# A change to a kernel

A Trainium2 kernel in raw Bass. Each change is traced through the code before it is run; then its result is given, and at the end why.

## The inputs

From the reference program:

~~~python
D_MODEL = 1024
BATCH = 1
SEQ = 512
DEPTH = 1
CHUNK = 64
N_MEM = 256
EPS = 1e-6
A_HEADS = 16
A_KV_HEADS = 2
A_HEAD_DIM = 64
A_GROUP = A_HEADS // A_KV_HEADS
WINDOW = 128
WIN_CHUNKS = WINDOW // CHUNK
KEY_SPAN = WIN_CHUNKS * CHUNK
REL_BUCKETS = 32
REL_MAX_DIST = WINDOW
X_HEADS = 4
X_HEAD_DIM = 128
POOL_WINDOWS = (2, 4, 8, 16)
POOL_GROUPS = len(POOL_WINDOWS)
POOL_GROUP_DIM = 128
POOL_WIDTH = POOL_GROUPS * POOL_GROUP_DIM
N_BRANCH = 3
D_FF = -(-8 * D_MODEL // 768) * 256
A_Q = A_HEADS * A_HEAD_DIM
A_KV = A_KV_HEADS * A_HEAD_DIM
X_Q = X_HEADS * X_HEAD_DIM
IN_COLS = A_Q + 2 * A_KV + X_Q + POOL_WIDTH + N_BRANCH * D_MODEL
kernel_name = "hybrid_swa_sink_pool_memxattn_block"
_drawn_inputs = setup_inputs
def setup_inputs(seed: int = 0) -> dict:
    key = jax.random.key(seed)
    ks = jax.random.split(key, 24)
    f32 = jnp.float32
    def nrm(k, shape, fan_in):
        return jax.random.normal(k, shape, f32) * (fan_in ** -0.5)
    def gain(k, shape):
        return jnp.ones(shape, f32) + 0.02 * jax.random.normal(k, shape, f32)
    L = DEPTH
    return {
        "x": jax.random.normal(ks[0], (BATCH, SEQ, D_MODEL), f32),
        "mem": jax.random.normal(ks[1], (BATCH, N_MEM, D_MODEL), f32),
        "norm_mix_pre": gain(ks[2], (L, D_MODEL)),
        "norm_mix_post": gain(ks[3], (L, D_MODEL)),
        "norm_mem": gain(ks[4], (L, D_MODEL)),
        "w_in": nrm(ks[5], (L, D_MODEL, IN_COLS), D_MODEL),
        "rel_bias": 0.1 * jax.random.normal(ks[6], (REL_BUCKETS, A_HEADS), f32),
        "attn_sinks": 0.5 * jax.random.normal(ks[7], (L, A_HEADS), f32),
        "w_mem_kv": nrm(ks[8], (L, D_MODEL, 2 * X_Q), D_MODEL),
        "w_pool_map": nrm(ks[9], (L, POOL_GROUPS, POOL_GROUP_DIM, POOL_GROUP_DIM), POOL_GROUP_DIM),
        "pool_scale": gain(ks[10], (L, POOL_WIDTH)),
        "w_branch_a": nrm(ks[11], (L, A_Q, D_MODEL), A_Q),
        "w_branch_x": nrm(ks[12], (L, X_Q, D_MODEL), X_Q),
        "w_branch_p": nrm(ks[13], (L, POOL_WIDTH, D_MODEL), POOL_WIDTH),
        "w_out": nrm(ks[14], (L, D_MODEL, D_MODEL), D_MODEL),
        "norm_ffn_pre": gain(ks[15], (L, D_MODEL)),
        "norm_ffn_post": gain(ks[16], (L, D_MODEL)),
        "w_ffn_gate": nrm(ks[17], (L, D_MODEL, D_FF), D_MODEL),
        "w_ffn_up": nrm(ks[18], (L, D_MODEL, D_FF), D_MODEL),
        "w_ffn_down": nrm(ks[19], (L, D_FF, D_MODEL), D_FF),
    }
def setup_inputs(seed=0):
    import zlib
    import numpy as np
    out = dict(_drawn_inputs(seed))
    spreads = {}
    factors = {'norm_mix_pre': 3.073,
     'norm_mix_post': 3.653,
     'norm_mem': 8.0,
     'rel_bias': 14.997,
     'attn_sinks': 64.0,
     'pool_scale': 9.841,
     'norm_ffn_pre': 3.447,
     'norm_ffn_post': 51.976}
    for name, (base, spread) in spreads.items():
        noise = np.random.default_rng([zlib.crc32(name.encode()), seed]).standard_normal(out[name].shape)
        drawn = base * np.exp(spread * noise) if base else spread * noise
        out[name] = __import__('jax').numpy.asarray(drawn.astype(out[name].dtype))
    for name, factor in factors.items():
        out[name] = (out[name] * factor).astype(out[name].dtype)
    return out
~~~

## The kernel

This version passes the check below. Parts that the changes do not touch are left out, as marked.

~~~python
import math
from contextlib import ExitStack
import numpy as np
import concourse.bass as bass
from concourse import mybir
F32 = mybir.dt.float32
F32R = mybir.dt.float32r
BF16 = mybir.dt.bfloat16
ALU = mybir.AluOpType
ACT = mybir.ActivationFunctionType
AX_X = mybir.AxisListType.X
P = 128
SEQ, D, N_MEM = 512, 1024, 256
TT, MT, KT = SEQ // P, N_MEM // P, D // P
# ... lines 15 to 18 left out
X_HEADS = 4
POOL_WINDOWS = (2, 4, 8, 16)
PAD = 16
D_FF = 2816
FT = D_FF // P
EPS = 1e-6
# ... lines 25 to 32 left out
A_UNITS = GROUPS * NC_
# ... lines 34 to 38 left out
TAIL = 8
# ... lines 40 to 65 left out
    for c, at in ((1, n - 2), (0, n - 6)):
# ... lines 67 to 71 left out
def encoder_block(nc, x, mem, g_mix_pre, g_mix_post, g_mem, w_in, rel_bias, sinks, w_mem_kv, w_pool_map,
# ... lines 73 to 79 left out
    at_stream = {g: n for n, g in enumerate(stream)}
# ... lines 81 to 86 left out
    def ap(t, offset, pattern):
        return bass.AP(t.tensor, t.offset + offset, pattern)
    def row_bcast(v, n=D):
        return ap(v, 0, [[0, P], [1, n]])
    BASE = 16512
    def sb(name, kb, shape, dt=F32):
        return nc.alloc_sbuf_tensor_at(name, shape, dt, offset=BASE + int(kb * KB))
    raw = [sb(f"raw{i}", 8 * i, [P, 2, 1024]) for i in range(2)]
    narrow_at = [16, 24, 32, 196]
    w_hi = [sb(f"w_hi{i}", a, [P, 8, P], F32R) for i, a in enumerate(narrow_at)]
# ... lines 97 to 102 stand in the diff
    bias = sb("bias", 104.5, [P, GROUPS, 4, KEYS])
    mv = sb("mv", 108.5, [P, MT, X_HEADS, P])
# ... lines 105 to 107 left out
    vT = sb("vT", 118.5, [P, CHUNK + SEQ])
    mrg_hi, mrg_lo = sb("mrg_hi", 96, [P, KT, SEQ], F32R), sb("mrg_lo", 112, [P, KT, SEQ], F32R)
    oa_hi, oa_lo = sb("oa_hi", 128, [P, 8, SEQ], F32R), sb("oa_lo", 144, [P, 8, SEQ], F32R)
# ... lines 111 to 119 stand in the diff
    rel_row = sb("rel_row", 180, [A_HEADS, 192])
    bias_back = sb("bias_back", 184, [P, GROUPS, 4, KEYS])
# ... lines 122 to 125 left out
    part = sb("part", 200, [P, SEQ])
    out_at = [40, 48, 56, 64, 72, 80, 88, 196]
    wo_hi = [sb(f"wo_hi{k}", a, [P, D], F32R) for k, a in enumerate(out_at)]
    wo_lo = [sb(f"wo_lo{k}", a + 4, [P, D], F32R) for k, a in enumerate(out_at)]
# ... lines 130 to 137 stand in the diff
    down_at = [188, 16, 24, 32, 196, 148, 156, 164, 172]
    ND = len(down_at)
    wd_hi = [sb(f"wd_hi{k}", a, [P, D], F32R) for k, a in enumerate(down_at)]
    wd_lo = [sb(f"wd_lo{k}", a + 4, [P, D], F32R) for k, a in enumerate(down_at)]
# ... lines 142 to 159 stand in the diff
    neg_max = [small(f"neg_max{i}", [P, 4]) for i in range(2)]
    sink_gap = [small(f"sink_gap{i}", [P, 4]) for i in range(2)]
    row_sum = [small(f"row_sum{i}", [P, 4]) for i in range(2)]
    denom = [small(f"denom{i}", [P, 4]) for i in range(2)]
    inv_denom = [small(f"inv_denom{i}", [P, 4]) for i in range(2)]
# ... lines 165 to 170 stand in the diff
            return pair[i // 2][:, i % 2, :]
        def row_banks(t):
            return pair[PAIR_OF[t]][:, :, :].rearrange("p a b -> p (a b)")
        def row_bank(t, h):
            return bk(2 * PAIR_OF[t] + h)
        scores = pair[2]
        def sem(name):
            return ctx.enter_context(nc.semaphore(name))
        raw_in = [sem(f"raw_in{i}") for i in range(2)]
        mem_loaded = [sem(f"mem_loaded{i}") for i in range(MT)]
        x_loaded = [sem(f"x_loaded{i}") for i in range(TT)]
        x_again = [sem(f"x_again{i}") for i in range(TT)]
# ... lines 183 to 201 stand in the diff
        w_mem_v = w_mem_kv.rearrange("(k p) n -> p k n", p=P)
        gate_v, up_v = (w.rearrange("(k p) n -> p k n", p=P) for w in (w_gate, w_up))
# ... lines 204 to 239 left out
        def wait_split_free(eng, s):
            kind, n = stream[s]
            if kind == "step" and n >= 3:
                eng.wait_ge(tile_full, step_end[n - 3])
            elif kind == "out" and n < 4:
                eng.wait_ge(tile_full, tile_no[("gate", 23)] + 1)
            elif kind == "out":
                eng.wait_ge(tile_full, len(tiles))
                eng.wait_ge(mrg_split, KT)
            elif kind == "ffn" and n < 3:
                eng.wait_ge(tile_full, len(tiles))
            elif kind == "ffn" and n == 3:
                eng.wait_ge(out_full, TT)
# ... lines 253 to 259 stand in the diff
                eng.wait_ge(ffn_full, 2 * FT)
            elif kind == "down":
                eng.wait_ge(down_used, n - ND + 1)
        def split_hi(eng, s):
            if s % 2 == 0:
                eng.wait_ge(raw_in[s // 2 % 2], 32 * (s // 4 + 1))
            wait_split_free(eng, s)
            eng.activation(split_at(s)[0], raw_view(s), ACT.Copy).then_inc(weights_hi, 1)
        def split_lo(eng, s):
            eng.wait_ge(weights_hi, s + 1)
            hi, lo = split_at(s)
            eng.tensor_tensor(lo, raw_view(s), hi.bitcast(F32), ALU.subtract).then_inc(weights_split, 1)
# ... lines 272 to 277 left out
        def o_at(u, hi):
            kind, a, b = unit_of(u)
            if kind == "a":
                return (oa_hi if hi else oa_lo)[:, 4 * a:4 * a + 4, CHUNK * b:CHUNK * b + CHUNK]
            return (ox_hi if hi else ox_lo)[:, a, 2 * P * b:2 * P * b + 2 * P]
# ... lines 283 to 291 stand in the diff
        E_MEM, E_X = 2 * MT, 2 * MT + 2 * TT
        E_MV, E_V = E_X + 2, E_X + 4
        block = ctx.enter_context(nc.Block())
        @block.sync
        def _(sp):
            chunks = len(stream) // 2
            def load_chunk(c):
                if c >= 2:
                    sp.wait_ge(weights_split, 2 * c - 2)
                for h, src in enumerate(chunk_halves(stream[2 * c])):
                    dst = raw[c % 2][:, h, :]
                    if len(src.shape) == 3:
                        dst = dst.rearrange("p (k n) -> p k n", k=4)
                    sp.dma_start(dst, src).then_inc(raw_in[c % 2], 16)
# ... lines 306 to 315 stand in the diff
            for half in range(2):
                for g in range(GROUPS):
                    for pr in range(4):
                        head = 8 * g + 4 * (pr % 2) + pr // 2 + 2 * half
                        sp.dma_start(bias_back[64 * half:64 * half + 64, g, pr, :],
# ... lines 321 to 345 stand in the diff
            pool.wait_ge(pool_chain, 1)
            pool.affine_select(out=ident[:, :], in_=ident[:, :], compare_op=ALU.not_equal, fill=1.0, base=0,
                               pattern=[[-1, P]], channel_multiplier=1).then_inc(consts_ready, 1)
            pool.memset(k_dup[:, :, 0:CHUNK], 0.0).then_inc(pads_ready, 1)
            pool.memset(vT[:, 0:CHUNK], 0.0).then_inc(pads_ready, 1)
            pool.wait_ge(consts_ready, PAD + 2)
            chain = [1]
            def link(ins):
                chain[0] += 1
# ... lines 355 to 362 stand in the diff
                inverse_rms(n)
            pool.wait_ge(rows_turned, E_V)
            for i in range(4):
                pool.memset(pooled[i][:, 0:PAD], 0.0).then_inc(pads_ready, 1)
            pool.wait_ge(pads_ready, 6)
            for g, w in enumerate(POOL_WINDOWS):
                src = pooled[g % 2]
# ... lines 370 to 380 left out
                pool.tensor_tensor(diff[:, PAD:], diff[:, PAD:], src[:, PAD:], ALU.subtract).then_inc(pool_diff_ready, 1)
            for n in range(NORM_MIX, NORM_MIX + 3 * TT):
                inverse_rms(n)
        def diff_at(g):
# ... lines 385 to 404 stand in the diff
                    act.wait_ge(o_full, u)
                act.activation(probsT[:, :, :], as4(bk(6)), ACT.Copy).then_inc(probsT_ready, 1)
            def exps(u):
# ... lines 408 to 410 left out
                if kind == "a":
                    for i in range(4):
                        act.activation(pr[:, i, :], pr[:, i, :], ACT.Exp, bias=neg_max[u % 2][:, i:i + 1],
                                       accum_out=row_sum[u % 2][:, i:i + 1])
                    act.activation(sink_gap[u % 2][:, :], sink_gap[u % 2][:, :], ACT.Exp).then_inc(exps_done, 1)
                else:
                    act.wait_ge(probs_turned, u - 1)
                    flat = pr[:, :, :].rearrange("p (t m) k -> p t (m k)", t=2)
                    for i in range(2):
                        ins = act.activation(flat[:, i, :], scores[:, i, 0:N_MEM], ACT.Exp,
                                             bias=neg_max[u % 2][:, i:i + 1], scale=X_SCALE,
                                             accum_out=row_sum[u % 2][:, i:i + 1])
# ... lines 423 to 426 left out
            def take(t):
                kind, i = t
                n = tile_no[t]
                src = bk(n % 4)
                act.wait_ge(tile_full, n + 1)
                if kind == "mem":
                    dst = mk[:, i, :] if i < X_HEADS else mvT[:, i - X_HEADS, :]
# ... lines 434 to 448 left out
                elif kind == "pin":
# ... lines 450 to 452 left out
                    act.activation(pooled[i % 2][:, PAD:], src, ACT.Copy).then_inc(tile_copied, 1)
                elif kind == "gate":
                    if i >= 12:
                        act.wait_ge(mrg_split, 2 * (i // 6) - 2)
                    act.activation(gates[:, i % 12, :], src, ACT.Copy).then_inc(tile_copied, 1)
                elif kind == "map":
                    act.activation(op_hi[:, i, :], src, ACT.Copy, scale=scale_p[:, i:i + 1]).then_inc(map_hi_done, 1)
# ... lines 460 to 465 left out
            def merged_hi(j):
                act.wait_ge(mixed_ready, j + 1)
# ... lines 468 to 484 stand in the diff
                    merged_hi(steps[s - 2][0][1])
                while done < stream_upto(s):
                    split_hi(act, done)
# ... lines 488 to 500 left out
                    sigmoids(steps[s][0][1])
            for j in (KT - 2, KT - 1):
# ... lines 503 to 511 stand in the diff
                done += 1
            for t in range(TT):
# ... lines 514 to 522 stand in the diff
            split_hi(act, done)
            done += 1
            h2_hi(TT - 1)
            for e in range(2 * FT):
# ... lines 527 to 530 left out
                if i < 2:
                    if f >= 1:
                        act.wait_ge(prod_ready, 2 * f - 1 + i)
                    act.activation(silu[i][:, :], bk(i), ACT.Silu).then_inc(silu_ready, 1)
                else:
                    n = 2 * f + i - 2
                    act.wait_ge(prod_ready, n + 1)
                    act.activation(f_hi[:, n, :], prod[i - 2][:, :], ACT.Copy).then_inc(f_hi_done, 1)
            while done < len(stream):
# ... lines 540 to 547 stand in the diff
            def link(ins):
# ... lines 549 to 559 stand in the diff
                ins = dve.tensor_copy(rel_row[:, a:b], relT[:, bucket:bucket + 1].to_broadcast([A_HEADS, b - a]))
# ... lines 561 to 574 stand in the diff
                dve.wait_ge(scores_full, u + 1)
                if kind == "a":
                    if u == 0:
# ... lines 578 to 581 left out
                        dve.wait_ge(smalls_loaded, 16 * 4)
                    if u >= 2:
                        dve.wait_ge(probs_turned, u - 1)
                    dve.scalar_tensor_tensor(out=pr[:, :, :].rearrange("p (a b) k -> p a b k", a=2),
# ... lines 586 to 588 left out
                                             op0=ALU.mult, op1=ALU.add).then_inc(scores_read, 1)
# ... lines 590 to 622 left out
            def merge(t):
# ... lines 624 to 631 left out
                dst = mixed[j % 2] if kind == "a" else part
                dve.tensor_tensor(dst[:, :], bk(n % 4), gate, ALU.mult).then_inc(tile_merged, 1)
                dve.wait_ge(tile_merged, merged_no[t])
                if kind != "a":
                    ins = dve.tensor_tensor(mixed[j % 2][:, :], mixed[j % 2][:, :], part[:, :], ALU.add)
# ... lines 637 to 640 left out
            def merged_lo(j):
                dve.wait_ge(mrg_hi_done, j + 1)
# ... lines 643 to 655 stand in the diff
                if 0 <= u - 2 < UNITS:
                    o_lo(u - 2)
# ... lines 658 to 661 left out
                while done < stream_upto(s):
# ... lines 663 to 669 stand in the diff
                            map_lo(t[1])
# ... lines 671 to 676 stand in the diff
                    for e in range(E_X, E_V):
                        dve.wait_ge(rows_turned, e + 1)
                        if e < E_MV:
                            dst = mv[:, e - E_X, :, :]
                        else:
                            dst = v_c[:, 4 * (e - E_MV):4 * (e - E_MV) + 4, :]
                        dve.tensor_copy(dst, as4(bk(4 + e % 4))).then_inc(turned_split, 1)
                if 0 <= u < UNITS:
                    normalise(u)
            for t in steps[NS - 1]:
# ... lines 687 to 703 stand in the diff
                done += 1
            dve.wait_ge(gain_loaded["post"], 16)
# ... lines 706 to 725 stand in the diff
                dve.wait_ge(ffn_full, e + 1)
                if i >= 2:
                    n = 2 * f + i - 2
                    dve.wait_ge(silu_ready, n + 1)
                    dve.tensor_tensor(prod[i - 2][:, :], silu[i - 2][:, :], bk(i), ALU.mult).then_inc(prod_ready, 1)
                split_lo(dve, done)
                done += 1
                if i >= 2:
                    dve.wait_ge(f_hi_done, n + 1)
                    dve.tensor_tensor(f_lo[:, n, :], prod[i - 2][:, :], f_hi[:, n, :].bitcast(F32), ALU.subtract)\
                       .then_inc(f_split, 1)
                    dve.wait_ge(f_split, n + 1)
            while done < len(stream):
                split_lo(dve, done)
# ... lines 740 to 746 stand in the diff
                pairs = [(whi, xhi), (whi, xlo), (wlo, xhi)]
                if swap:
                    pairs = [(xhi, whi), (xhi, wlo), (xlo, whi)]
# ... lines 750 to 761 stand in the diff
                dst = bk(n % 4)
# ... lines 763 to 768 left out
                if kind == "map":
                    pe.wait_ge(pool_diff_ready, i + 1)
                    pe.matmul(dst, w_map[:, i, :], diff_at(i)[:, PAD:], start=True, stop=True).then_inc(tile_full, 1)
                    return
                whi, wlo = w_hi[s % 3], w_lo[s % 3]
                pe.wait_ge(weights_split, at_stream[("step", s)] + 1)
                if kind == "mem":
                    xhi, xlo, dst = memT_hi, memT_lo, dst[:, 0:N_MEM]
# ... lines 777 to 798 left out
            def unit_scores(u):
# ... lines 800 to 804 left out
                if kind == "a":
                    pe.wait_ge(tile_copied, copied_no[("q", 4 * a + 3)])
                    for pr in range(4):
                        lo = 64 * (pr // 2)
# ... lines 809 to 811 left out
                else:
                    pe.wait_ge(tile_copied, copied_no[("qx", a)])
                    for i in range(2):
                        at = P * (2 * b + i)
                        ins = pe.matmul(scores[:, i, 0:N_MEM], qx[:, a, at:at + P], mk[:, a, :], start=True, stop=True)
                ins.then_inc(scores_full, 1)
            def unit_turn(u):
# ... lines 819 to 821 left out
                for i in range(4):
                    dst = i if u < A_UNITS else 2 * (i % 2) + i // 2
                    ins = pe.transpose(bk(6)[:, P * dst:P * dst + P], probs[u % 2][:, i, :], ident[:, :])
                ins.then_inc(probs_turned, 1)
            def unit_out(u):
# ... lines 827 to 830 left out
                if kind == "a":
                    for half in range(2):
                        ins = pe.matmul(bk(7)[64 * half:64 * half + 64, 0:2 * P], v_c[:, b, 64 * a:64 * a + 64],
                                        probsT[:, 2 * half:2 * half + 2, :], start=True, stop=True)
                else:
                    for m in range(MT):
# ... lines 837 to 852 stand in the diff
                u = s - UNIT0
# ... lines 854 to 858 left out
                    midway = None
# ... lines 860 to 869 stand in the diff
                        pe.wait_ge(turned_split, e - 3)
                        for h in range(X_HEADS):
                            ins = pe.transpose(bk(4 + e % 4)[:, P * h:P * h + P], mvT[:, h, P * m:P * m + P], ident[:, :])
                        ins.then_inc(rows_turned, 1)
                    for half in range(2):
                        e = E_MV + half
                        pe.wait_ge(turned_split, e - 3)
                        for i in range(4):
                            c = 4 * half + i
# ... lines 879 to 890 stand in the diff
                for k in range(KT):
                    if t == 0:
                        pe.wait_ge(weights_split, at_stream[("out", k)] + 1)
                        pe.wait_ge(mrg_split, k + 1)
                    for h in range(2):
# ... lines 896 to 906 stand in the diff
                                h2T_hi[:, k, lo:hi], h2T_lo[:, k, lo:hi], k == 0, k == KT - 1)
                return ins
            for e in range(EARLY):
                pe.wait_ge(weights_split, at_stream[("ffn", e)] + 1)
                pe.wait_ge(turned_split, E_V + 6)
                ffn_part(e, 0, 3 * P)
            turn_h2(TT - 1)
            pe.wait_ge(turned_split, E_V + 8)
            for e in range(EARLY):
                ffn_part(e, 3 * P, SEQ).then_inc(ffn_full, 1)
            for e in range(EARLY, 2 * FT):
                f, i = divmod(e, 4)
                pe.wait_ge(weights_split, at_stream[("ffn", e)] + 1)
# ... lines 920 to 928 stand in the diff
                return ins
            pe.wait_ge(turned_split, E_V + 8)
            for k in range(FT - TAIL):
                pe.wait_ge(weights_split, at_stream[("down", k)] + 1)
                pe.wait_ge(f_split, k + 1)
                for t in (0, 3, 1, 2):
                    if k == 0 and t == 1:
                        pe.wait_ge(silu_ready, FT)
                        pe.wait_ge(prod_ready, FT)
# ... lines 938 to 949 stand in the diff
def kernel(**inputs):
# ... lines 951 to 954 left out
    for name in _INS:
        a = np.ascontiguousarray(inputs[name])
        if name != "rel_bias":
# ... lines 958 to 965 stand in the diff
        arrays[f"in_{name}"] = a
# ... lines 967 to 971 left out
~~~

## The check

Each version is built for the chip and then run in the instruction-level simulator with its race detector on. The run must end, and the outputs must be finite and agree with the reference within bounds. A version can fail by a data race, a semaphore race, a deadlock, NaN or inf, wrong values, a read of memory that it has not written, or a refusal by the build. The simulator fills memory that was never written with NaN and refuses most reads of bytes that still belong to an earlier tile. The race detector takes semaphore waits and drains, with what follows from them, as order. Queue order serves between TensorE's matmuls and transposes, except in the row-tile case below; on another engine it does not order a compute instruction's write after an earlier compute instruction's read, whatever the distance. It also counts as data races, when nothing orders them, two engines on one PSUM bank and 32-partition quadrant, reads included; two matmuls from different row tiles of one tiling mode into one bank and quadrant; and two Pool instructions in which different Q7 cores both read or both write the same 16 partitions, the cores being counted from each operand's start partition. A wait on an engine's compute instruction covers its earlier compute instructions. Most reads of SBUF or PSUM bytes last written under another tensor's name are refused, padding included.

## Change 1, to the kernel above

~~~diff
--- before.py
+++ after.py
@@ -97,6 +97,7 @@
     w_lo = [sb(f"w_lo{i}", a + 4, [P, 8, P], F32R) for i, a in enumerate(narrow_at)]
     hT_hi, hT_lo = sb("hT_hi", 40, [P, KT, SEQ], F32R), sb("hT_lo", 56, [P, KT, SEQ], F32R)
     memT_hi, memT_lo = sb("memT_hi", 72, [P, KT, N_MEM], F32R), sb("memT_lo", 80, [P, KT, N_MEM], F32R)
+    hT, memT = sb("hT", 56, [P, KT, SEQ]), sb("memT", 80, [P, KT, N_MEM])
     gates = sb("gates", 72, [P, 12, SEQ])
     k_dup = sb("k_dup", 96, [P, GROUPS, CHUNK + SEQ])
     v_c = sb("v_c", 100.5, [P, NC_, P])
@@ -111,9 +112,8 @@
     x_in = sb("x_in", 128, [P, TT, D])
     mem_in = sb("mem_in", 144, [P, MT, D])
     square0 = sb("square0", 152, [P, D])
-    g_mem_b = sb("g_mem_b", 156, [P, D])
     q = sb("q", 160, [P, 4, NC_, 2, CHUNK])
-    g_mix_pre_b = sb("g_mix_pre_b", 172, [P, D])
+    diag_in = sb("diag_in", 173, [P, MT + TT, P])
     ox_hi, ox_lo = sb("ox_hi", 160, [P, 4, SEQ], F32R), sb("ox_lo", 168, [P, 4, SEQ], F32R)
     op_hi, op_lo = sb("op_hi", 176, [P, 4, SEQ], F32R), sb("op_lo", 184, [P, 4, SEQ], F32R)
     mvT = sb("mvT", 176, [P, X_HEADS, N_MEM])
@@ -130,8 +130,9 @@
     x1 = sb("x1", 128, [P, TT, D])
     g_post_b = sb("g_post_b", 144, [P, D])
     h2T_hi, h2T_lo = sb("h2T_hi", 148, [P, KT, SEQ], F32R), sb("h2T_lo", 164, [P, KT, SEQ], F32R)
+    h2T = sb("h2T", 164, [P, KT, SEQ])
     y = [sb(f"y{i}", 180 + 4 * i, [P, D]) for i in range(2)]
-    g_ffn_pre_b = sb("g_ffn_pre_b", 188, [P, D])
+    diag_h2 = sb("diag_h2", 188, [P, TT, P])
     f_hi, f_lo = sb("f_hi", 40, [P, FT, SEQ], F32R), sb("f_lo", 84, [P, FT, SEQ], F32R)
     silu = [sb(f"silu{i}", 180 + 2 * i, [P, SEQ]) for i in range(2)]
     prod = [sb(f"prod{i}", 184 + 2 * i, [P, SEQ]) for i in range(2)]
@@ -142,18 +143,17 @@
     w_map = sb("w_map", 204, [P, 4, P])
     square1 = sb("square1", 204, [P, D], BF16)
     ident = sb("ident", 206, [P, P])
-    gain_row = [sb(f"gain_row{i}", 188 + 4 * i, [1, D]) for i in range(2)]
-    ones_row = sb("ones_row", 196, [1, P])
     small_at = [206.5]
     def small(name, shape):
         t = sb(name, small_at[0], shape)
         small_at[0] += 32 * math.ceil(4 * int(np.prod(shape[1:])) / 32) / KB
         return t
+    gain_cols = {n: small(f"gain_{n}", [P, KT]) for n in ("mem", "pre", "ffn_pre")}
     sink = small("sink", [P, GROUPS, 4])
     scale_p = small("scale_p", [P, 4])
     inv_count = small("inv_count", [P, PAD])
-    minus_half = small("minus_half", [P, 1])
-    sumsq = small("sumsq", [P, 20])
+    minus_half, warm = small("minus_half", [P, 1]), small("warm", [P, 1])
+    part_meansq = small("part_meansq", [P, 26])
     meansq = small("meansq", [P, 20])
     rstd = small("rstd", [P, 20])
     row_max = [small(f"row_max{i}", [P, 4]) for i in range(2)]
@@ -165,6 +165,8 @@
     assert small_at[0] <= 207.8
     rel_dram = nc.dram_tensor("rel_scratch", [A_HEADS, 192], F32, kind="Internal").ap()
     NORM_MEM, NORM_X, NORM_MIX, NORM_POST = 0, MT, MT + TT, MT + 3 * TT
+    norm_parts = [1] * NORM_MIX + [2, 1] * TT + [2] * TT
+    norm_part = [sum(norm_parts[:n]) for n in range(len(norm_parts))]
     with ExitStack() as ctx:
         pair = [ctx.enter_context(nc.psum_tensor(f"pair{i}", [P, 2, SEQ], F32)) for i in range(4)]
         def bk(i):
@@ -183,19 +185,18 @@
         gain_loaded = {n: sem(f"gain_{n}") for n in ("mem", "pre", "post", "ffn_pre", "ffn_post")}
         rel_loaded, rel_built, rel_saved, bias_loaded = (sem(n) for n in ("rel_loaded", "rel_built", "rel_saved", "bias_loaded"))
         smalls_loaded = sem("smalls_loaded")
-        consts_ready, pads_ready = sem("consts_ready"), sem("pads_ready")
-        ones_ready, gain_spread, gain_copied = sem("ones_ready"), sem("gain_spread"), sem("gain_copied")
+        consts_ready, pads_ready, warmed = sem("consts_ready"), sem("pads_ready"), sem("warmed")
         pool_chain, vec_chain = sem("pool_chain"), sem("vec_chain")
         weights_hi, weights_split = sem("weights_hi"), sem("weights_split")
         squares_summed, rstd_ready = sem("squares_summed"), sem("rstd_ready")
-        rows_normed, rows_turned, turned_hi, turned_split = (sem(n) for n in ("rows_normed", "rows_turned", "turned_hi", "turned_split"))
+        diag_ready, rows_turned, turned_scaled, turned_hi, turned_split = (sem(n) for n in ("diag_ready", "rows_turned", "turned_scaled", "turned_hi", "turned_split"))
         tile_full, tile_copied, tile_merged = sem("tile_full"), sem("tile_copied"), sem("tile_merged")
         scores_full, scores_read, neg_max_ready, exps_done = (sem(n) for n in ("scores_full", "scores_read", "neg_max_ready", "exps_done"))
         probs_ready, probs_turned, probsT_ready = (sem(n) for n in ("probs_ready", "probs_turned", "probsT_ready"))
         o_full, o_hi_done, o_split = sem("o_full"), sem("o_hi_done"), sem("o_split")
         pool_diff_ready, map_hi_done = sem("pool_diff_ready"), sem("map_hi_done")
         sigmoid_ready, mixed_ready, mrg_hi_done, mrg_split = (sem(n) for n in ("sigmoid_ready", "mixed_ready", "mrg_hi_done", "mrg_split"))
-        out_full, x1_ready, h2_ready = sem("out_full"), sem("x1_ready"), sem("h2_ready")
+        out_full, rows_gained, x1_ready = sem("out_full"), sem("rows_gained"), sem("x1_ready")
         ffn_full, silu_ready, prod_ready, f_hi_done, f_split = (sem(n) for n in ("ffn_full", "silu_ready", "prod_ready", "f_hi_done", "f_split"))
         down_used, down_full, result_ready, stored = (sem(n) for n in ("down_used", "down_full", "result_ready", "stored"))
         w_in_v = w_in.rearrange("(k p) n -> p k n", p=P)
@@ -253,7 +254,7 @@
             elif kind == "ffn":
                 eng.wait_ge(ffn_full, n - 3)
             elif kind == "down" and n == 0:
-                eng.wait_ge(h2_ready, TT)
+                eng.wait_ge(rows_turned, E_V + 2 * TT)
             elif kind == "down" and n < 4:
                 eng.wait_ge(ffn_full, 2 * FT - 4 + n)
             elif kind == "down" and n < ND:
@@ -283,9 +284,9 @@
         def o_psum(u):
             v = bk(7)[:, 0:2 * P]
             return v.rearrange("p (j q) -> p j q", j=4) if u < A_UNITS else v
-        def turned_at(e, hi):
+        def turned_at(e, part):
             t, h = (e // 2, e % 2) if e < 2 * MT else (e // 2 - MT, e % 2)
-            dst = ((memT_hi, memT_lo) if e < 2 * MT else (hT_hi, hT_lo))[0 if hi else 1]
+            dst = ((memT_hi, memT_lo, memT) if e < 2 * MT else (hT_hi, hT_lo, hT))[("hi", "lo", "all").index(part)]
             return dst[:, 4 * h:4 * h + 4, P * t:P * t + P]
         def as4(v):
             return v.rearrange("p (j q) -> p j q", j=4)
@@ -306,10 +307,16 @@
             for m in range(MT):
                 sp.dma_start(mem_in[:, m, :], mem[P * m:P * m + P, :]).then_inc(mem_loaded[m], 16)
             load_chunk(0)
+            load_chunk(1)
             for t in range(TT):
                 sp.dma_start(x_in[:, t, :], x[P * t:P * t + P, :]).then_inc(x_loaded[t], 16)
-            load_chunk(1)
-            load_chunk(2)
+            for half in range(2):
+                sp.dma_start(sink[64 * half:64 * half + 64, :, :], ap(sinks, 8 * half, [[0, 64], [4, 2], [1, 4]]))\
+                  .then_inc(smalls_loaded, 16)
+            sp.dma_start(scale_p[:, :], pool_scale).then_inc(smalls_loaded, 16)
+            for c in range(2, 6):
+                load_chunk(c)
+            sp.dma_start(w_map[:, :, :], w_pool_map.rearrange("g c d -> c g d")).then_inc(smalls_loaded, 16)
             sp.wait_ge(rel_built, 1)
             sp.dma_start(rel_dram, rel_row[:, :]).then_inc(rel_saved, 16)
             sp.wait_ge(rel_saved, 16)
@@ -321,25 +328,25 @@
                                      ap(rel_dram, 192 * head, [[1, CHUNK], [1, KEYS]]))\
                           .then_inc(bias_loaded, 16)
             last_out = at_stream[("out", KT - 1)] // 2
-            for c in range(3, chunks):
+            for c in range(6, chunks):
                 load_chunk(c)
                 if c == last_out:
                     sp.wait_ge(tile_full, len(tiles))
                     for t in range(TT):
                         sp.dma_start(x1[:, t, :], x[P * t:P * t + P, :]).then_inc(x_again[t], 16)
                     sp.dma_start(g_post_b[:, :], row_bcast(g_mix_post)).then_inc(gain_loaded["post"], 16)
-                    sp.dma_start(g_ffn_pre_b[:, :], row_bcast(g_ffn_pre)).then_inc(gain_loaded["ffn_pre"], 16)
                 if c == at_stream[("ffn", 20)] // 2:
-                    sp.wait_ge(h2_ready, TT)
+                    sp.wait_ge(x1_ready, TT)
                     sp.dma_start(g_post_b[:, :], row_bcast(g_ffn_post)).then_inc(gain_loaded["ffn_post"], 16)
             for t in range(TT):
-                sp.wait_ge(result_ready, t + 1)
-                sp.dma_start(out[P * t:P * t + P, :], x1[:, t, :]).then_inc(stored, 16)
-            sp.wait_ge(stored, 16 * TT)
+                for h in range(2):
+                    sp.wait_ge(result_ready, 2 * t + h + 1)
+                    sp.dma_start(out[P * t:P * t + P, 512 * h:512 * h + 512], x1[:, t, 512 * h:512 * h + 512])\
+                      .then_inc(stored, 16)
+            sp.wait_ge(stored, 32 * TT)
         @block.gpsimd
         def _(pool):
             pool.memset(ident[:, :], 0.0).then_inc(pool_chain, 1)
-            pool.memset(ones_row[:, :], 1.0).then_inc(ones_ready, 1)
             pool.memset(minus_half[:, :], -0.5).then_inc(consts_ready, 1)
             for i in range(PAD):
                 pool.memset(inv_count[:, i:i + 1], 1.0 / (i + 1)).then_inc(consts_ready, 1)
@@ -355,8 +362,12 @@
                 ins.then_inc(pool_chain, 1)
                 pool.wait_ge(pool_chain, chain[0])
             def inverse_rms(n):
-                pool.wait_ge(squares_summed, n + 1)
-                link(pool.tensor_scalar(meansq[:, n:n + 1], sumsq[:, n:n + 1], 1.0 / D, EPS, ALU.mult, ALU.add))
+                c = norm_part[n]
+                pool.wait_ge(squares_summed, c + 1)
+                link(pool.tensor_scalar(meansq[:, n:n + 1], part_meansq[:, c:c + 1], 1.0, EPS, ALU.mult, ALU.add))
+                if norm_parts[n] == 2:
+                    pool.wait_ge(squares_summed, c + 2)
+                    link(pool.tensor_tensor(meansq[:, n:n + 1], meansq[:, n:n + 1], part_meansq[:, c + 1:c + 2], ALU.add))
                 pool.tensor_tensor(rstd[:, n:n + 1], meansq[:, n:n + 1], minus_half[:, :], ALU.pow)\
                     .then_inc(rstd_ready, 1)
             for n in range(MT + TT):
@@ -385,20 +396,19 @@
             return pooled[2 + (g + 1) % 2]
         @block.scalar
         def _(act):
-            for i, (name, g) in enumerate((("mem", g_mem), ("pre", g_mix_pre))):
-                act.dma_start(gain_row[i][:, :], ap(g, 0, [[D, 1], [1, D]])).then_inc(gain_loaded[name], 16)
+            for name, g in (("mem", g_mem), ("pre", g_mix_pre), ("ffn_pre", g_ffn_pre)):
+                act.dma_start(gain_cols[name][:, :], g).then_inc(gain_loaded[name], 16)
             act.dma_start(relT[:, :], rel_bias).then_inc(rel_loaded, 16)
-            for half in range(2):
-                act.dma_start(sink[64 * half:64 * half + 64, :, :], ap(sinks, 8 * half, [[0, 64], [4, 2], [1, 4]]))\
-                   .then_inc(smalls_loaded, 16)
-            act.dma_start(scale_p[:, :], pool_scale).then_inc(smalls_loaded, 16)
-            act.dma_start(w_map[:, :, :], w_pool_map.rearrange("g c d -> c g d")).then_inc(smalls_loaded, 16)
-            def sum_squares(src, n, scratch):
-                act.activation(scratch, src, ACT.Square, accum_out=sumsq[:, n:n + 1]).then_inc(squares_summed, 1)
-                act.wait_ge(squares_summed, n + 1)
+            act.wait_ge(consts_ready, 1)
+            act.activation(warm[:, :], minus_half[:, :], ACT.Square).then_inc(warmed, 1)
+            def mean_square(src, n, scratch, h=0):
+                c = norm_part[n] + h
+                act.activation(scratch, src, ACT.Square, scale=1.0 / math.sqrt(D),
+                               accum_out=part_meansq[:, c:c + 1]).then_inc(squares_summed, 1)
+                act.wait_ge(squares_summed, c + 1)
             def turn_hi(e):
-                act.wait_ge(rows_turned, e + 1)
-                act.activation(turned_at(e, True), as4(bk(4 + e % 4)), ACT.Copy).then_inc(turned_hi, 1)
+                act.wait_ge(turned_scaled, e + 1)
+                act.activation(turned_at(e, "hi"), turned_at(e, "all"), ACT.Copy).then_inc(turned_hi, 1)
             def probsT_copy(u):
                 act.wait_ge(probs_turned, u + 1)
                 if u >= 1:
@@ -468,17 +478,17 @@
                 act.activation(mrg_hi[:, j, :], mixed[j % 2][:, :], ACT.Copy).then_inc(mrg_hi_done, 1)
             for m in range(MT):
                 act.wait_ge(mem_loaded[m], 16)
-                sum_squares(mem_in[:, m, :], NORM_MEM + m, square0[:, :])
+                mean_square(mem_in[:, m, :], NORM_MEM + m, square0[:, :])
+            split_hi(act, 0)
             for e in range(E_MEM):
                 turn_hi(e)
-                if e % 2 == 1:
-                    split_hi(act, e // 2)
+            split_hi(act, 1)
             done = 2
             for s in range(NS):
                 u = s - UNIT0
                 if s < TT:
                     act.wait_ge(x_loaded[s], 16)
-                    sum_squares(x_in[:, s, :], NORM_X + s, square0[:, :])
+                    mean_square(x_in[:, s, :], NORM_X + s, square0[:, :])
                 if 0 <= u - 2 < UNITS:
                     o_hi(u - 2)
                 if s >= 2 and steps[s - 2][0][0] == "p":
@@ -503,9 +513,9 @@
                 merged_hi(j)
             def h2_hi(t):
                 for h in range(2):
-                    act.wait_ge(rows_turned, E_V + 2 * t + h + 1)
-                    act.activation(h2T_hi[:, 4 * h:4 * h + 4, P * t:P * t + P], as4(row_bank(t, h)), ACT.Copy)\
-                        .then_inc(turned_hi, 1)
+                    act.wait_ge(turned_scaled, E_X + 2 * t + h + 1)
+                    dst = (slice(None), slice(4 * h, 4 * h + 4), slice(P * t, P * t + P))
+                    act.activation(h2T_hi[dst], h2T[dst], ACT.Copy).then_inc(turned_hi, 1)
             n_out = at_stream[("ffn", 0)]
             while done < n_out:
                 split_hi(act, done)
@@ -514,9 +524,10 @@
                 if t >= 1:
                     h2_hi(t - 1)
                 act.wait_ge(out_full, t + 1)
-                sum_squares(row_banks(t), NORM_MIX + 2 * t, square1[:, :])
+                for h in range(2):
+                    mean_square(row_bank(t, h), NORM_MIX + 2 * t, square1[:, 0:512], h)
                 act.wait_ge(x1_ready, t + 1)
-                sum_squares(x1[:, t, :], NORM_MIX + 2 * t + 1, square1[:, :])
+                mean_square(x1[:, t, :], NORM_MIX + 2 * t + 1, square1[:, :])
                 if t < 3:
                     split_hi(act, done)
                     done += 1
@@ -540,8 +551,9 @@
                 split_hi(act, done)
                 done += 1
             for t in range(TT):
-                act.wait_ge(down_full, t + 1)
-                sum_squares(row_banks(t), NORM_POST + t, square1[:, :])
+                for h in range(2):
+                    act.wait_ge(down_full, 2 * t + h + 1)
+                    mean_square(row_bank(t, h), NORM_POST + t, square1[:, 0:512], h)
         @block.vector
         def _(dve):
             chain = [0]
@@ -549,11 +561,6 @@
                 chain[0] += 1
                 ins.then_inc(vec_chain, 1)
                 dve.wait_ge(vec_chain, chain[0])
-            def copy_gain(i, dst):
-                dve.wait_ge(gain_spread, i + 1)
-                dve.tensor_copy(dst, pair[i][:, :, :].rearrange("p a b -> p (a b)")).then_inc(gain_copied, 1)
-                dve.wait_ge(gain_copied, i + 1)
-            copy_gain(0, g_mem_b[:, :])
             dve.wait_ge(rel_loaded, 16)
             ranges = bucket_ranges()
             for n, (a, b, bucket) in enumerate(ranges):
@@ -561,14 +568,20 @@
                 if n == len(ranges) - 1:
                     ins = dve.memset(rel_row[:, b:192], 0.0)
             ins.then_inc(rel_built, 1)
-            def norm_rows(src, n, gain):
+            def make_diag(dst, n):
                 dve.wait_ge(rstd_ready, n + 1)
-                dve.scalar_tensor_tensor(out=src, in0=src, scalar=rstd[:, n:n + 1], in1=gain, op0=ALU.mult,
-                                         op1=ALU.mult).then_inc(rows_normed, 1)
+                dve.tensor_scalar(dst, ident[:, :], rstd[:, n:n + 1], None, ALU.mult).then_inc(diag_ready, 1)
+            def turned_gain(dst, src, h, name):
+                dve.tensor_tensor(dst, as4(src),
+                                  gain_cols[name][:, 4 * h:4 * h + 4].unsqueeze(2).to_broadcast([P, 4, P]),
+                                  ALU.mult).then_inc(turned_scaled, 1)
+            def turn_scale(e):
+                dve.wait_ge(rows_turned, e + 1)
+                turned_gain(turned_at(e, "all"), bk(4 + e % 4), e % 2, "mem" if e < E_MEM else "pre")
             def turn_lo(e):
                 dve.wait_ge(turned_hi, e + 1)
-                dve.tensor_tensor(turned_at(e, False), as4(bk(4 + e % 4)), turned_at(e, True).bitcast(F32),
-                                  ALU.subtract).then_inc(turned_split, 1)
+                dve.tensor_tensor(turned_at(e, "lo"), turned_at(e, "all"), turned_at(e, "hi").bitcast(F32), ALU.subtract)\
+                   .then_inc(turned_split, 1)
             def maxima(u):
                 kind, a, b = unit_of(u)
                 pr, mx = probs[u % 2], row_max[u % 2]
@@ -643,13 +656,17 @@
                 dve.tensor_tensor(mrg_lo[:, j, :], mixed[j % 2][:, :], mrg_hi[:, j, :].bitcast(F32), ALU.subtract)\
                    .then_inc(mrg_split, 1)
                 dve.wait_ge(mrg_split, j + 1)
+            dve.wait_ge(consts_ready, PAD + 2)
             for m in range(MT):
-                norm_rows(mem_in[:, m, :], NORM_MEM + m, g_mem_b[:, :])
-            copy_gain(1, g_mix_pre_b[:, :])
+                make_diag(diag_in[:, m, :], NORM_MEM + m)
+            dve.wait_ge(gain_loaded["mem"], 16)
+            for e in range(E_MEM):
+                turn_scale(e)
+            split_lo(dve, 0)
             for e in range(E_MEM):
                 turn_lo(e)
-                if e % 2 == 1:
-                    split_lo(dve, e // 2)
+            split_lo(dve, 1)
+            dve.wait_ge(gain_loaded["pre"], 16)
             done = 2
             for s in range(NS):
                 u = s - UNIT0
@@ -663,7 +680,7 @@
                     split_lo(dve, done)
                     done += 1
                 if s < TT:
-                    norm_rows(x_in[:, s, :], NORM_X + s, g_mix_pre_b[:, :])
+                    make_diag(diag_in[:, MT + s, :], NORM_X + s)
                 if s >= 1:
                     for t in steps[s - 1]:
                         if t[0] == "map":
@@ -671,6 +688,8 @@
                         elif t[0] in "axp":
                             merge(t)
                 if 1 <= s < 5:
+                    for e in range(E_MEM + 2 * (s - 1), E_MEM + 2 * s):
+                        turn_scale(e)
                     for e in range(E_MEM + 2 * (s - 1), E_MEM + 2 * s):
                         turn_lo(e)
                 if s == 11:
@@ -687,17 +706,23 @@
                 merge(t)
             for j in (KT - 2, KT - 1):
                 merged_lo(j)
-            def post_norm(t, n, ready, full):
-                dve.wait_ge(rstd_ready, n + 1)
-                link(dve.scalar_tensor_tensor(out=y[t % 2][:, :], in0=row_banks(t), scalar=rstd[:, n:n + 1],
-                                              in1=g_post_b[:, :], op0=ALU.mult, op1=ALU.mult))
-                dve.tensor_tensor(x1[:, t, :], x1[:, t, :], y[t % 2][:, :], ALU.add).then_inc(ready, 1)
+            def gained(t, h, n, number):
+                dve.wait_ge(squares_summed, norm_part[n] + h + 1)
+                dve.tensor_tensor(y[t % 2][:, 512 * h:512 * h + 512], row_bank(t, h),
+                                  g_post_b[:, 512 * h:512 * h + 512], ALU.mult).then_inc(rows_gained, 1)
+                dve.wait_ge(rows_gained, number)
+            def add_rows(t, n, lo, hi):
+                return dve.scalar_tensor_tensor(out=x1[:, t, lo:hi], in0=y[t % 2][:, lo:hi], scalar=rstd[:, n:n + 1],
+                                                in1=x1[:, t, lo:hi], op0=ALU.mult, op1=ALU.add)
+            def h2_scale(t):
+                for h in range(2):
+                    dve.wait_ge(rows_turned, E_V + 2 * t + h + 1)
+                    turned_gain(h2T[:, 4 * h:4 * h + 4, P * t:P * t + P], row_bank(t, h), h, "ffn_pre")
             def h2_lo(t):
                 for h in range(2):
-                    e = 2 * t + h
-                    dve.wait_ge(turned_hi, E_X + e + 1)
+                    dve.wait_ge(turned_hi, E_X + 2 * t + h + 1)
                     dst = (slice(None), slice(4 * h, 4 * h + 4), slice(P * t, P * t + P))
-                    dve.tensor_tensor(h2T_lo[dst], as4(row_bank(t, h)), h2T_hi[dst].bitcast(F32), ALU.subtract)\
+                    dve.tensor_tensor(h2T_lo[dst], h2T[dst], h2T_hi[dst].bitcast(F32), ALU.subtract)\
                        .then_inc(turned_split, 1)
             while done < at_stream[("ffn", 0)]:
                 split_lo(dve, done)
@@ -706,20 +731,23 @@
             dve.wait_ge(gain_loaded["ffn_pre"], 16)
             for t in range(TT):
                 if t >= 1:
+                    h2_scale(t - 1)
                     h2_lo(t - 1)
                 dve.wait_ge(x_again[t], 16)
                 if t >= 2:
-                    dve.wait_ge(rows_turned, E_V + 2 * t - 2)
-                post_norm(t, NORM_MIX + 2 * t, x1_ready, out_full)
+                    dve.wait_ge(x1_ready, t - 1)
+                for h in range(2):
+                    gained(t, h, NORM_MIX + 2 * t, 2 * t + h + 1)
+                dve.wait_ge(rstd_ready, NORM_MIX + 2 * t + 1)
+                add_rows(t, NORM_MIX + 2 * t, 0, D).then_inc(x1_ready, 1)
                 n = NORM_MIX + 2 * t + 1
-                dve.wait_ge(rstd_ready, n + 1)
-                dve.scalar_tensor_tensor(out=y[t % 2][:, :], in0=x1[:, t, :], scalar=rstd[:, n:n + 1],
-                                         in1=g_ffn_pre_b[:, :], op0=ALU.mult, op1=ALU.mult).then_inc(h2_ready, 1)
                 if t < 3:
                     split_lo(dve, done)
                     done += 1
+                make_diag(diag_h2[:, t, :], n)
             split_lo(dve, done)
             done += 1
+            h2_scale(TT - 1)
             h2_lo(TT - 1)
             for e in range(2 * FT):
                 f, i = divmod(e, 4)
@@ -740,7 +768,13 @@
                 done += 1
             dve.wait_ge(gain_loaded["ffn_post"], 16)
             for t in range(TT):
-                post_norm(t, NORM_POST + t, result_ready, down_full)
+                if t >= 2:
+                    dve.wait_ge(result_ready, 2 * t - 2)
+                for h in range(2):
+                    gained(t, h, NORM_POST + t, 2 * TT + 2 * t + h + 1)
+                dve.wait_ge(rstd_ready, NORM_POST + t + 1)
+                for h in range(2):
+                    add_rows(t, NORM_POST + t, 512 * h, 512 * h + 512).then_inc(result_ready, 1)
         @block.tensor
         def _(pe):
             def three(dst, whi, wlo, xhi, xlo, first, last, swap=False):
@@ -750,12 +784,15 @@
                 for n, (a, b) in enumerate(pairs):
                     ins = pe.matmul(dst, a, b, start=first and n == 0, stop=last and n == 2)
                 return ins
+            def turn_by(dst, src, diag):
+                for i in range(4):
+                    ins = pe.matmul(dst[:, P * i:P * i + P], src[:, P * i:P * i + P], diag, start=True, stop=True)
+                ins.then_inc(rows_turned, 1)
             def turn_rows(src, e):
+                pe.wait_ge(diag_ready, e // 2 + 1)
                 if E_MEM <= e:
-                    pe.wait_ge(turned_split, e - 3)
-                for i in range(4):
-                    ins = pe.transpose(bk(4 + e % 4)[:, P * i:P * i + P], src[:, P * i:P * i + P], ident[:, :])
-                ins.then_inc(rows_turned, 1)
+                    pe.wait_ge(turned_scaled, e - 3)
+                turn_by(bk(4 + e % 4), src, diag_in[:, e // 2, :])
             def tile(t, s, midway=None):
                 kind, i = t
                 n = tile_no[t]
@@ -837,16 +874,7 @@
                         ins = pe.matmul(bk(7)[:, 0:2 * P], mv[:, m, a, :], probsT[:, 2 * m:2 * m + 2, :],
                                         start=(m == 0), stop=(m == MT - 1))
                 ins.then_inc(o_full, 1)
-            pe.wait_ge(ones_ready, 1)
-            for i, name in enumerate(("mem", "pre")):
-                pe.wait_ge(gain_loaded[name], 16)
-                for h in range(2):
-                    ins = pe.matmul(bk(2 * i + h), ones_row[:, :], gain_row[i][:, 512 * h:512 * h + 512],
-                                    start=True, stop=True)
-                ins.then_inc(gain_spread, 1)
-            pe.wait_ge(consts_ready, PAD + 2)
             for m in range(MT):
-                pe.wait_ge(rows_normed, m + 1)
                 for h in range(2):
                     turn_rows(mem_in[:, m, 512 * h:512 * h + 512], 2 * m + h)
             for s in range(NS):
@@ -860,10 +888,10 @@
                 if 0 <= u - 1 < UNITS:
                     unit_out(u - 1)
                 if s < TT:
-                    pe.wait_ge(rows_normed, MT + s + 1)
                     for h in range(2):
                         turn_rows(x_in[:, s, 512 * h:512 * h + 512], E_MEM + 2 * s + h)
                 if s == 10:
+                    pe.wait_ge(consts_ready, PAD + 2)
                     pe.wait_ge(tile_copied, copied_no[("v", 0)])
                     for m in range(MT):
                         e = E_X + m
@@ -879,12 +907,9 @@
                             ins = pe.transpose(bk(4 + e % 4)[:, P * i:P * i + P], vT[:, CHUNK * c:CHUNK * c + P], ident[:, :])
                         ins.then_inc(rows_turned, 1)
             def turn_h2(t):
-                pe.wait_ge(h2_ready, t + 1)
-                for h in range(2):
-                    for i in range(4):
-                        at = P * (4 * h + i)
-                        ins = pe.transpose(row_bank(t, h)[:, P * i:P * i + P], y[t % 2][:, at:at + P], ident[:, :])
-                    ins.then_inc(rows_turned, 1)
+                pe.wait_ge(diag_ready, MT + TT + t + 1)
+                for h in range(2):
+                    turn_by(row_bank(t, h), x1[:, t, 512 * h:512 * h + 512], diag_h2[:, t, :])
             for t in range(TT):
                 if t == 1:
                     pe.wait_ge(tile_merged, merged_no[tiles[-1]])
@@ -896,11 +921,9 @@
                         ins = three(row_bank(t, h), wo_hi[k][:, 512 * h:512 * h + 512], wo_lo[k][:, 512 * h:512 * h + 512],
                                     mrg_hi[:, k, P * t:P * t + P], mrg_lo[:, k, P * t:P * t + P],
                                     k == 0, k == KT - 1, swap=True)
-                    if t == TT - 1 and k == 5:
-                        turn_h2(TT - 2)
+                    if t >= 1 and k == 5:
+                        turn_h2(t - 1)
                 ins.then_inc(out_full, 1)
-                if 1 <= t < TT - 1:
-                    turn_h2(t - 1)
             def ffn_part(e, lo, hi):
                 for k in range(KT):
                     ins = three(bk(e % 4)[:, lo:hi], w_hi[e % 4][:, k, :], w_lo[e % 4][:, k, :],
@@ -920,9 +943,9 @@
                 if f >= 1:
                     pe.wait_ge(silu_ready if i < 2 else prod_ready, 2 * f - 1 + i % 2)
                 ffn_part(e, 0, SEQ).then_inc(ffn_full, 1)
-            def down(t, k, inc=None):
+            def down(t, k, halves=(0, 1)):
                 s = k % ND
-                for h in range(2):
+                for h in halves:
                     ins = three(row_bank(t, h), wd_hi[s][:, 512 * h:512 * h + 512], wd_lo[s][:, 512 * h:512 * h + 512],
                                 f_hi[:, k, P * t:P * t + P], f_lo[:, k, P * t:P * t + P],
                                 k == 0, k == FT - 1, swap=True)
@@ -938,12 +961,13 @@
                     ins = down(t, k)
                 ins.then_inc(down_used, 1)
             for t in range(TT):
-                for k in range(FT - TAIL, FT):
-                    if t == 0:
-                        pe.wait_ge(weights_split, at_stream[("down", k)] + 1)
-                        pe.wait_ge(f_split, k + 1)
-                    ins = down(t, k)
-                ins.then_inc(down_full, 1)
+                for h in range(2):
+                    for k in range(FT - TAIL, FT):
+                        if t == 0 and h == 0:
+                            pe.wait_ge(weights_split, at_stream[("down", k)] + 1)
+                            pe.wait_ge(f_split, k + 1)
+                        ins = down(t, k, (h,))
+                    ins.then_inc(down_full, 1)
 _INS = ["x", "mem", "norm_mix_pre", "norm_mix_post", "norm_mem", "w_in", "rel_bias", "attn_sinks", "w_mem_kv",
         "w_pool_map", "pool_scale", "w_branch_a", "w_branch_x", "w_branch_p", "w_out", "norm_ffn_pre",
         "norm_ffn_post", "w_ffn_gate", "w_ffn_up", "w_ffn_down"]
@@ -958,8 +982,8 @@
             a = a[0]
         if name == "rel_bias":
             a = a.T
-        elif name == "pool_scale":
-            a = a.reshape(4, P).T
+        elif name in ("pool_scale", "norm_mem", "norm_mix_pre", "norm_ffn_pre"):
+            a = a.reshape(-1, P).T
         elif name == "attn_sinks":
             a = a.reshape(GROUPS, 2, 2, 2).transpose(2, 0, 3, 1)
         a = np.ascontiguousarray(a)
~~~

### Trace

1. Hunks in order.
- SBUF: `hT` at 56, `memT` at 80 and `h2T` at 164 alias the `_lo` tensors. `diag_in` is at 173 and `diag_h2` at 188. The broadcast gain tiles and `gain_row`/`ones_row` are gone.
- Smalls: `gain_cols`, `warm` and `part_meansq` are added.
- `norm_parts`/`norm_part` are added. Semaphores `warmed`, `diag_ready`, `turned_scaled` and `rows_gained` come; `rows_normed`, `h2_ready`, `ones_ready`, `gain_spread` and `gain_copied` go.
- The down-0 split waits on `rows_turned`.
- SP: smalls move here, the rel work comes after chunk 5, stores go by halves.
- Pool: a mean square may have two parts. ACT: `mean_square`, and `turn_hi` reads SBUF.
- DVE: `make_diag`, `turn_scale`, `gained`, `add_rows`. PE: `turn_by` matmuls, `turn_h2` at k == 5, last down tiles by halves.
- Host: three gains reshaped to [128, 8].

2. Small space. From 206.5: gains 3×32=96, sink 32, scale_p 32, inv_count 64, minus_half+warm 64, part_meansq 104→128, meansq 96, rstd 96, twelve [P,4] at 32 = 384. The sum is 992 bytes against 1.3 KiB = 1331, so the assert holds. 16512+207.8·1024 ≈ 229299, under 229376.

3. Part counts. `[1]*6 + [2,1]*4 + [2]*4` has 18 entries and sums to 26, the width of `part_meansq`. Columns: mem 0,1; x 2..5; mix t takes 6+3t, 7+3t and x1 8+3t; post 18+2t. ACT issues them in that order, each with a self wait, so `squares_summed` c+1 names the right write. Scale 1/32 squared is 1/D; Pool adds EPS once, then the second part. Correct.

4. Does the matmul turn rows rightly? `pe.matmul(dst, src block, diag)` gives out[m,n] = Σ src[k,m]·diag[k,n] = src[n,m]·rstd[n]: transposed and scaled, all F32. The four column blocks each use start=True; that clears bits, not data, as the Trainium skill's PSUM page states, and nothing accumulates there. The gain column `[:, 4h:4h+4]` holds gain[128k+p] from `reshape(-1, P).T`, which fits feature 128k+p on partition p.

5. `diag_ready`: mem 1,2; x 3..6; h2 7..10. PE waits e//2+1: e=0→1, e=4→3, e=11→6; h2 waits MT+TT+t+1 = 7..10. The raw `mem_in`/`x_in` reads on PE have no direct load wait; the chain load → ACT square → Pool rstd → DVE diag → PE supplies it. `ident` for DVE is covered by `consts_ready, PAD + 2` = 18 increments (1+16+1), and PE takes the same wait before its first transpose at s == 10.

6. Aliases. `turn_scale` writes `memT` bytes of e, `turn_hi` waits `turned_scaled` e+1 and reads them, `turn_lo` waits `turned_hi` e+1 and rewrites the same bytes as `memT_lo`. Would a later read under `memT` meet bytes named `_lo`? No: each e has its own column/chunk region and its reads precede that write. The DVE read-after-write is ordered through ACT. Input and output addresses coincide elementwise, so the subtraction in place is sound. `h2T` follows the same pattern with counts E_X+2t+h+1 = 13..20, following 12 earlier scalings.

7. PSUM reuse in turning: e=4 waits `turned_scaled` 1 (e=0 read out of bank 4); e=11 waits 8. ACT no longer reads these banks. At s == 10, e=12..15 wait `turned_split` 9..12, which lie after the scalings.

8. Deadlock in the preamble? ACT: squares, split_hi 0, turn_hi 0..3, split_hi 1. DVE: diag 0,1, scale 0..3, split_lo 0, turn_lo, split_lo 1. Every wait is met by something earlier on the other side. In step s of 1..4, ACT's turn_hi now depends on DVE, whose split_lo and make_diag of the same step precede turn_scale. Those need ACT's mean_square and split_hi of step s; the printed order puts both before the left-out lines 488-500. No turn_hi stands before them in the step, so the new dependence makes no cycle. The exact place of turn_hi in the left-out lines is not printed.

9. SP order: chunk 5 waits `weights_split` 8, then w_map, then rel. The unit-0 wait `16 * 4` on smalls comes after step 10's transposes, where more than eight weights are split. All four increments still exist, two sinks, scale_p and w_map. `rel_built` is raised at DVE's start. The order holds.

10. `diag_in` 173..176 overlaps q's last quarter. Writing q waits `tile_full` of a PE tile after the last turn_rows, and a wait on PE covers earlier ones. `diag_h2` 188..190 overlaps op_lo, read by PE before `out_full`, and wd_hi[0], whose split now waits `rows_turned` E_V+8 = 24, after PE's last diag read. relT's address is left out.

11. Output phase. DVE t=0: gained needs squares 7 then 8, rstd 7, add gives x1_ready 1; ACT squares x1; rstd 8; make_diag 7th. PE at t=1, k=5 turns rows 0; DVE t=1 h2_scale(0) waits 17, 18; ACT h2_hi(0) waits 13, 14. At t=3 PE turns rows 2, early ffn waits E_V+6, then turn_h2(3) waits diag 10, reachable from DVE's t=3. No cycle. ACT reading bank h=1 while DVE reads h=0 is a different bank; DVE waits for ACT's part on each bank.

12. `y` reuse: gained(2) waits `x1_ready` 1, which is add_rows(0); gained(3) waits 2. `rows_gained` runs 1..8, then 9..16. The post phase waits `result_ready` 2t−2: 2 and 4, both halves of t−2. y over silu/prod is freed by the `f_hi_done` and `f_split` waits. g_post_b reload waits `x1_ready` 4, after all gained reads.

13. Last downs: each h runs k=14..21 and raises `down_full` 2t+h+1. ACT reads one bank while PE writes the next bank. TAIL 8 ≤ ND 9 keeps slots alive for h=1. Stores: 8×16 = 128 = 32·TT, waits 1..8.

14. Legality: DVE takes one PSUM input and a stride-0 SBUF gain; the tensor_scalar pointer is [P,1] F32; Pool touches only SBUF. `warm` reads minus_half after `consts_ready` 1, Pool's first such increment. Tensor and semaphore both named gain_mem: the Trainium skill does not say that names clash across kinds.

15. Weighing: no fault was found. The riskiest new access is the in-place `_lo` write over `hT`/`h2T`, closed by `dve.wait_ge(turned_hi, ...)`. Leftover doubt lies in unseen lines and the shared name. The forecast is a pass.

Verdict before the run: it passes the check (chance of passing: 85 in 100).

### Result

The version passed the check.

## Why change 1 passed

A near version failed with a data race:

~~~text
PsumBankConflict: PSUM bank conflict (core 0): Activation READ(pair2) and the earlier DVE READ(pair2) both use PSUM bank 4, partitions 0-31, and nothing orders them: the earlier instruction is DVE instruction #378 and engine Activation is only synchronized with DVE instructions through #377.
Prior Instruction I-2410 : DVE TensorTensor wait:S[out_full]>=1 out=[dt.float32@y0_121_set:[[1024, 128], [1, 512]]] in=[dt.float32@pair2_set:[[1024, 128], [1, 512]], dt.float32@g_post_b_117_set:[[1024, 128], [1, 512]]] op=AluOpType.mult  update:S[rows_gained]++1
[cut]
~~~

From that version to this one (the hunks that bear on the fault; 4 others are left out):

~~~diff
--- before.py
+++ after.py
@@ -166,5 +166,6 @@
     rel_dram = nc.dram_tensor("rel_scratch", [A_HEADS, 192], F32, kind="Internal").ap()
     NORM_MEM, NORM_X, NORM_MIX, NORM_POST = 0, MT, MT + TT, MT + 3 * TT
-    NORMS = NORM_POST + TT
+    norm_parts = [1] * NORM_MIX + [2, 1] * TT + [2] * TT
+    norm_part = [sum(norm_parts[:n]) for n in range(len(norm_parts))]
     with ExitStack() as ctx:
         pair = [ctx.enter_context(nc.psum_tensor(f"pair{i}", [P, 2, SEQ], F32)) for i in range(4)]
@@ -400,7 +402,9 @@
             act.wait_ge(consts_ready, 1)
             act.activation(warm[:, :], minus_half[:, :], ACT.Square).then_inc(warmed, 1)
-            def mean_square(src, n, scratch):
-                act.activation(scratch, src, ACT.Square, scale=1.0 / math.sqrt(D), accum_out=part_meansq[:, n:n + 1]).then_inc(squares_summed, 1)
-                act.wait_ge(squares_summed, n + 1)
+            def mean_square(src, n, scratch, h=0):
+                c = norm_part[n] + h
+                act.activation(scratch, src, ACT.Square, scale=1.0 / math.sqrt(D),
+                               accum_out=part_meansq[:, c:c + 1]).then_inc(squares_summed, 1)
+                act.wait_ge(squares_summed, c + 1)
             def turn_hi(e):
                 act.wait_ge(turned_scaled, e + 1)
@@ -521,5 +525,6 @@
                     h2_hi(t - 1)
                 act.wait_ge(out_full, t + 1)
-                mean_square(row_banks(t), NORM_MIX + 2 * t, square1[:, :])
+                for h in range(2):
+                    mean_square(row_bank(t, h), NORM_MIX + 2 * t, square1[:, 0:512], h)
                 act.wait_ge(x1_ready, t + 1)
                 mean_square(x1[:, t, :], NORM_MIX + 2 * t + 1, square1[:, :])
@@ -546,10 +551,8 @@
                 split_hi(act, done)
                 done += 1
-            for t in range(TT - 1):
-                act.wait_ge(down_full, t + 1)
-                mean_square(row_banks(t), NORM_POST + t, square1[:, :])
-            for h in range(2):
-                act.wait_ge(down_full, TT + h)
-                mean_square(row_bank(TT - 1, h), NORM_POST + TT - 1 + h, square1[:, 0:512])
+            for t in range(TT):
+                for h in range(2):
+                    act.wait_ge(down_full, 2 * t + h + 1)
+                    mean_square(row_bank(t, h), NORM_POST + t, square1[:, 0:512], h)
         @block.vector
         def _(dve):
@@ -704,6 +707,6 @@
             for j in (KT - 2, KT - 1):
                 merged_lo(j)
-            def gained(t, h, number, full, count):
-                dve.wait_ge(full, count)
+            def gained(t, h, n, number):
+                dve.wait_ge(squares_summed, norm_part[n] + h + 1)
                 dve.tensor_tensor(y[t % 2][:, 512 * h:512 * h + 512], row_bank(t, h),
                                   g_post_b[:, 512 * h:512 * h + 512], ALU.mult).then_inc(rows_gained, 1)
@@ -728,15 +731,14 @@
             dve.wait_ge(gain_loaded["ffn_pre"], 16)
             for t in range(TT):
+                if t >= 1:
+                    h2_scale(t - 1)
+                    h2_lo(t - 1)
                 dve.wait_ge(x_again[t], 16)
                 if t >= 2:
                     dve.wait_ge(x1_ready, t - 1)
                 for h in range(2):
-                    gained(t, h, 2 * t + h + 1, out_full, t + 1)
-                if t >= 1:
-                    h2_scale(t - 1)
+                    gained(t, h, NORM_MIX + 2 * t, 2 * t + h + 1)
                 dve.wait_ge(rstd_ready, NORM_MIX + 2 * t + 1)
                 add_rows(t, NORM_MIX + 2 * t, 0, D).then_inc(x1_ready, 1)
-                if t >= 1:
-                    h2_lo(t - 1)
                 n = NORM_MIX + 2 * t + 1
                 if t < 3:
@@ -770,5 +772,5 @@
                     dve.wait_ge(result_ready, 2 * t - 2)
                 for h in range(2):
-                    gained(t, h, 2 * TT + 2 * t + h + 1, down_full, t + 1 + (h if t == TT - 1 else 0))
+                    gained(t, h, NORM_POST + t, 2 * TT + 2 * t + h + 1)
                 dve.wait_ge(rstd_ready, NORM_POST + t + 1)
                 for h in range(2):
~~~

The delicate point is two engines reading one PSUM bank after a projection. ACT squares `row_bank(t, h)` while DVE multiplies it by `g_post_b`, and both become ready once PE has filled the row. In `gained` the deciding line is `dve.wait_ge(squares_summed, norm_part[n] + h + 1)`. For t = 0 the values are 7 and 8, raised by ACT's square of that same bank. ACT may then read bank h = 1 while DVE reads h = 0, which is a different bank.

The near version had `dve.wait_ge(full, count)` with `out_full, t + 1`, and ACT waited for the same `out_full` before squaring `row_banks(t)`. The message shows the DVE multiply with `wait:S[out_full]>=1` and an Activation READ of pair2 on bank 4. The Activation instruction is not printed; it is likely the square of row 0. The near post phase had the same pattern through `down_full` (not run that far).

The rule is in the check's text and the message: two engines on one bank and quadrant conflict, reads included. The Trainium skill's PSUM page says the same of the chip, where such reads return wrong data. In the kernel before the change, `post_norm` waited on `rstd_ready` before reading `row_banks(t)`, so ACT's square came first.

The trace in hindsight. The forecast was right. Step 11 decided it: "DVE waits for ACT's part on each bank", with 7 and 8 for t = 0. Steps 3, 12 and 13 carry the same counts to the end: 26 parts, `rows_gained` 1 to 16, stores to 128. No step that bears on the verdict is false; step 1 is too wide in saying that the broadcast gain tiles are gone, since `g_post_b` stays and only `g_mem_b`, `g_mix_pre_b` and `g_ffn_pre_b` go. Step 15 named the `_lo` aliases as the riskiest access; the near run points to the shared bank reads, which step 11 had closed. Step 9 places unit 0 after step 10 although the value of `UNIT0` is not printed, and step 8 relies on the unseen place of `turn_hi`. The pass settles, for the builder and the simulator, the shared name `gain_mem`, the aliases, and the absence of a cycle in those unseen lines.

To carry over. When a PSUM read on one engine is moved ahead of a statistic that used to order it, check that it still waits for the other engine's read of the same bank, not merely for the matmul that filled it. When the wait is split by bank, recount the offset of every part.
